# A change to a kernel

A Trainium2 kernel in raw Bass. Each change is traced through the code before it is run; then its result is given, and at the end why.

## The inputs

From the reference program:

~~~python
D_MODEL = 2048
BATCH = 1
SEQ = 256
DEPTH = 1
FOX_HEADS = 8
FOX_HEAD_DIM = 128
FOX_WIDTH = FOX_HEADS * FOX_HEAD_DIM
SWA_Q_HEADS = 16
SWA_KV_HEADS = 2
SWA_HEAD_DIM = 64
SWA_WIDTH = SWA_Q_HEADS * SWA_HEAD_DIM
SWA_KV_WIDTH = SWA_KV_HEADS * SWA_HEAD_DIM
WINDOW = 128
Q_BLOCK = 128
ROPE_THETA = 10000.0
PLE_DIM = 256
NORM_EPS = 1e-6
SPLIT_SIZES = (
    FOX_WIDTH,
    FOX_WIDTH,
    FOX_WIDTH,
    FOX_WIDTH,
    FOX_HEADS,
    SWA_WIDTH,
    SWA_KV_WIDTH,
    SWA_KV_WIDTH,
    SWA_WIDTH,
    D_MODEL,
    D_MODEL,
)
N_IN = sum(SPLIT_SIZES)
kernel_name = "fox_swa_sink_gated_hybrid"
_drawn_inputs = setup_inputs
def setup_inputs(seed: int = 0) -> dict:
    key = jax.random.key(seed)
    ks = jax.random.split(key, 16)
    f32 = jnp.float32
    x = jax.random.normal(ks[0], (BATCH, SEQ, D_MODEL), f32)
    p = jax.random.normal(ks[1], (DEPTH, BATCH, SEQ, PLE_DIM), f32)
    offset = jax.random.randint(ks[2], (BATCH, 1), 0, 1024, dtype=jnp.int32)
    positions = (offset + jnp.arange(SEQ, dtype=jnp.int32)[None, :]).astype(jnp.int32)
    pre_norm_g = 1.0 + 0.05 * jax.random.normal(ks[3], (DEPTH, D_MODEL), f32)
    w_in = jax.random.normal(ks[4], (DEPTH, D_MODEL, N_IN), f32) * D_MODEL ** -0.5
    b_forget = jax.random.uniform(ks[5], (DEPTH, FOX_HEADS), f32, 1.0, 4.0)
    sinks = 0.5 * jax.random.normal(ks[6], (DEPTH, SWA_Q_HEADS), f32)
    w_o_fox = jax.random.normal(ks[7], (DEPTH, FOX_WIDTH, D_MODEL), f32) * FOX_WIDTH ** -0.5
    w_o_swa = jax.random.normal(ks[8], (DEPTH, SWA_WIDTH, D_MODEL), f32) * SWA_WIDTH ** -0.5
    w_out = jax.random.normal(ks[9], (DEPTH, D_MODEL, D_MODEL), f32) * D_MODEL ** -0.5
    post_norm_g = 1.0 + 0.05 * jax.random.normal(ks[10], (DEPTH, D_MODEL), f32)
    w_ple = jax.random.normal(ks[11], (DEPTH, PLE_DIM, D_MODEL), f32) * PLE_DIM ** -0.5
    w_ple_gate = jax.random.normal(ks[12], (DEPTH, D_MODEL, D_MODEL), f32) * D_MODEL ** -0.5
    return {"x": x, "p": p, "positions": positions, "pre_norm_g": pre_norm_g, "w_in": w_in,
            "b_forget": b_forget, "sinks": sinks, "w_o_fox": w_o_fox, "w_o_swa": w_o_swa,
            "w_out": w_out, "post_norm_g": post_norm_g, "w_ple": w_ple, "w_ple_gate": w_ple_gate}
def setup_inputs(seed=0):
    import zlib
    import numpy as np
    out = dict(_drawn_inputs(seed))
    spreads = {}
    factors = {'sinks': 6.554}
    for name, (base, spread) in spreads.items():
        noise = np.random.default_rng([zlib.crc32(name.encode()), seed]).standard_normal(out[name].shape)
        drawn = base * np.exp(spread * noise) if base else spread * noise
        out[name] = __import__('jax').numpy.asarray(drawn.astype(out[name].dtype))
    for name, factor in factors.items():
        out[name] = (out[name] * factor).astype(out[name].dtype)
    return out
~~~

## The kernel

This version passes the check below. Parts that the changes do not touch are left out, as marked.

~~~python
from contextlib import ExitStack
import numpy as np
import concourse.bass as bass
from concourse import mybir
F32 = mybir.dt.float32
F32R = mybir.dt.float32r
I32 = mybir.dt.int32
ACT = mybir.ActivationFunctionType
ALU = mybir.AluOpType
AX = mybir.AxisListType
P = 128
D_MODEL, SEQ = 2048, 256
FOX_HEADS, FOX_DIM = 8, 128
FOX_WIDTH = FOX_HEADS * FOX_DIM
SWA_HEADS, SWA_KV, SWA_DIM = 16, 2, 64
SWA_WIDTH = SWA_HEADS * SWA_DIM
KV_WIDTH = SWA_KV * SWA_DIM
GROUP = SWA_HEADS // SWA_KV
PLE_DIM = 256
EPS = 1e-6
ROPE_THETA = 10000.0
HALF = SWA_DIM // 2
MASKED = -1e30
NT = SEQ // P
KT = D_MODEL // P
N = 512
UK = 2
RING = 4
NC = D_MODEL // N
UPC = KT // UK
UPO = FOX_WIDTH // P // UK
_SIZES = (FOX_WIDTH,) * 4 + (FOX_HEADS, SWA_WIDTH, KV_WIDTH, KV_WIDTH, SWA_WIDTH, D_MODEL, D_MODEL)
C_QA, C_KA, C_VA, C_ZA, C_F, C_QB, C_KB, C_VB, C_ZB, C_GA, C_GB = np.cumsum((0,) + _SIZES[:-1]).tolist()
KVF = 2 * KV_WIDTH + FOX_HEADS
CHUNKS = [("kvf", 0, C_KB), ("qb", 0, C_QB), ("qb", 1, C_QB + N), ("zb", 0, C_ZB), ("zb", 1, C_ZB + N)]
# ... lines 36 to 38 left out
NCH = len(CHUNKS)
U_MIX = NCH * UPC
MIX_UNITS = 2 * UPC + 2 * UPO
E0, E1 = 1, NC - 1
U_E0 = U_MIX + NC * MIX_UNITS
U_OUT = U_E0 + E0
U_E1 = U_OUT + NC * UPC
U_GATE = U_E1 + E1
U_END = U_GATE + NC * UPC
G_MIX = NCH
G_E0 = G_MIX + 4 * NC
G_OUT = G_E0 + E0
G_E1 = G_OUT + NC
G_GATE = G_E1 + E1
HEADS = SWA_HEADS + FOX_HEADS
SCORES_AT = [5 * UPC + 2 * h for h in range(SWA_HEADS)] + [72, 76, 80, 84, 101, 103, 105, 107]
HEAD_AT = {u: h for h, u in enumerate(SCORES_AT)}
DECAY_AT = 14
BIAS_AT = 22
T_USES = [(12, "kbT", 0), (20, "qbT", 0), (21, "qbT", 1), (28, "qbT", 2), (29, "qbT", 3), (31, "pT", 0),
# ... lines 59 to 64 left out
T_INDEX = {use[1:]: i for i, use in enumerate(T_USES)}
T_AT = {}
for _u in T_USES:
    T_AT.setdefault(_u[0], []).append(_u[1:])
T_MIX = len(T_USES)
T_XN = T_MIX + 2 * NC
# ... lines 71 to 73 left out
ROUND = 12582912.0
PI_BELOW = 3.1415925
def build(nc, x, p, positions, pre_norm_g, w_in, b_forget, sinks, w_o_fox, w_o_swa, w_out, post_norm_g,
          w_ple, w_ple_gate, inv_freq, out):
    ctx = ExitStack()
    def sb(name, shape, dt=F32, stack=ctx):
        return stack.enter_context(nc.sbuf_tensor(name, shape, dt))
    def sem(name):
        return ctx.enter_context(nc.semaphore(name))
    with ctx:
# ... lines 84 to 91 left out
        g1T = sb("g1T", [P, KT])
        sumsq = sb("sumsq", [P, NT])
        rms = sb("rms", [P, 5, NT])
        sumsq2 = sb("sumsq2", [P, NC, NT])
        rms2 = sb("rms2", [P, 3, NT])
        with ExitStack() as early:
            x_in = sb("x_in", [P, NT, D_MODEL], stack=early)
# ... lines 99 to 101 left out
            x_new = sb("x_new", [P, NT, D_MODEL], stack=late)
# ... lines 103 to 133 left out
        sg = sb("sg", [P, 2, NT, N])
# ... lines 135 to 137 left out
        g2_sb = sb("g2_sb", [P, D_MODEL])
        decay_rows = probsT[0:FOX_HEADS, 0, :]
        acc = [ctx.enter_context(nc.psum_tensor(f"acc{i}", [P, NT, N], F32)) for i in range(2)]
        tp = [ctx.enter_context(nc.psum_tensor(f"tp{i}", [P, N], F32)) for i in range(2)]
        sc = ctx.enter_context(nc.psum_tensor("sc", [P, N], F32))
        ov = ctx.enter_context(nc.psum_tensor("ov", [P, N], F32))
        four = [tp[0], tp[1], sc, ov]
        w_loaded = [sem(f"w_loaded{i}") for i in range(RING)]
        hi_ready, lo_ready, unit_done = sem("hi_ready"), sem("lo_ready"), sem("unit_done")
        acc_out = [sem("acc_out0"), sem("acc_out1")]
        t_done = sem("t_done")
        t_out = [sem("t_out0"), sem("t_out1")]
        x_loaded = [sem(f"x_loaded{i}") for i in range(4)]
        g1_loaded, pos_loaded, small_loaded, p_loaded = sem("g1_loaded"), sem("pos_loaded"), sem("small_loaded"), sem("p_loaded")
        late_loaded = [sem("x_res_loaded"), sem("g2_loaded")]
        ident_ready, masks_ready, const_ready = sem("ident_ready"), sem("masks_ready"), sem("const_ready")
# ... lines 154 to 166 left out
        merged_ready = sem("merged_ready")
        sq_ready = sem("sq_ready")
# ... lines 169 to 171 left out
        decay_dram = nc.dram_tensor("decay_dram", (FOX_HEADS, 3 * P), F32, kind="Internal").ap()
        x_v = x.rearrange("b (t p) d -> p (b t) d", p=P)
# ... lines 174 to 180 left out
        def width(u):
            return KVF if isinstance(u, int) and u < UPC else N
        def loaded(slot, turn_):
            if isinstance(turn_, int) and turn_ < UPC // RING:
                return 32 * (turn_ + 1)
            return turn_ * 16 + 16 + 16 * (UPC // RING)
        def t_bank(i):
            return tp[i % 2]
        def left(eng, g):
            eng.wait_ge(acc_out[g % 2], g // 2 + 1)
        def t_left(eng, i):
            eng.wait_ge(t_out[i % 2], i // 2 + 1)
        block = ctx.enter_context(nc.Block())
        @block.sync
        def _(sp):
            def load(u, slot, view, k, cols):
                count = sp.lower_val(u - RING + 1)
                dma = sp.dma_start(w_st[:, slot, :, :], view[:, k:k + UK, cols])
                dma.wait_op(lo_ready, count, "sem-ge")
                dma.then_inc(w_loaded[slot], 16)
            for t in range(NT):
                sp.dma_start(x_in[:, t, 0:N], x_v[:, t, 0:N]).then_inc(x_loaded[0], 16)
            for u in range(UPC):
                if u >= RING:
                    sp.wait_ge(lo_ready, u - RING + 1)
                s, k = u % RING, UK * u
                sp.dma_start(w_st[:, s, :, 0:2 * KV_WIDTH],
                             w_in_v[:, k:k + UK, C_KB:C_KB + 2 * KV_WIDTH]).then_inc(w_loaded[s], 16)
                sp.dma_start(w_st[:, s, :, 2 * KV_WIDTH:KVF],
                             w_in_v[:, k:k + UK, C_F:C_F + FOX_HEADS]).then_inc(w_loaded[s], 16)
                if u < 3:
                    for t in range(NT):
                        cols = slice((u + 1) * N, (u + 2) * N)
                        sp.dma_start(x_in[:, t, cols], x_v[:, t, cols]).then_inc(x_loaded[u + 1], 16)
            for c in range(1, NCH):
                for j in range(UPC):
                    load(c * UPC + j, j % RING, w_in_v, UK * j, slice(CHUNKS[c][2], CHUNKS[c][2] + N))
            with sp.Fori(0, NC) as i:
                u = i * MIX_UNITS + U_MIX
                for j in range(UPC):
                    load(u + j, j % RING, w_in_v, UK * j, bass.ds(i * N + C_GA, N))
                for j in range(UPC):
                    load(u + (UPC + j), j % RING, w_in_v, UK * j, bass.ds(i * N + C_GB, N))
                for j in range(UPO):
                    load(u + (2 * UPC + j), j % RING, swa_v, UK * j, bass.ds(i * N, N))
                for j in range(UPO):
                    load(u + (2 * UPC + UPO + j), j % RING, fox_v, UK * j, bass.ds(i * N, N))
            for n in range(E0):
                load(U_E0 + n, (U_E0 + n) % RING, ple_w, 0, slice(n * N, (n + 1) * N))
            with sp.Fori(0, NC) as i:
                u = i * UPC + U_OUT
                for j in range(UPC):
                    load(u + j, (U_OUT + j) % RING, out_w, UK * j, bass.ds(i * N, N))
                    if j == UPC - 2:
                        sp.dma_start(x_res[:, :, bass.ds(i * N, N)], x_v[:, :, bass.ds(i * N, N)]).then_inc(late_loaded[0], 16)
                        sp.dma_start(g2_sb[:, bass.ds(i * N, N)],
                                     post_norm_g[0, bass.ds(i * N, N)].partition_broadcast(P)).then_inc(late_loaded[1], 16)
            for n in range(E1):
                load(U_E1 + n, (U_E1 + n) % RING, ple_w, 0, slice((E0 + n) * N, (E0 + n + 1) * N))
            with sp.Fori(0, NC) as i:
                u = i * UPC + U_GATE
                for j in range(UPC):
                    load(u + j, j % RING, gate_w, UK * j, bass.ds(i * N, N))
            sp.wait_ge(result_ready, NC)
            sp.dma_start(out_v[:, :, (NC - 1) * N:], sg[:, (NC - 1) % 2, :, :]).then_inc(stored[(NC - 1) % 2], 16)
            for s in stored:
                sp.wait_ge(s, 16 * NC // 2)
        @block.gpsimd
        def _(pool):
# ... lines 250 to 274 left out
            for c in range(3):
# ... lines 276 to 299 left out
                if c:
                    pool.tensor_tensor(rot[:, :, :], rtmp[:, :, :], rot[:, :, :], ALU.add).then_inc(rope_done, 1)
                else:
                    for kv in range(SWA_KV):
# ... lines 304 to 310 left out
            pool.tensor_tensor(rms2[:, 2, :], rms2[:, 0, :], rms2[:, 1, :], ALU.pow).then_inc(pow2_ready, 1)
        @block.scalar
        def _(act):
            act.dma_start(pos_i[:, :], positions).then_inc(pos_loaded, 16)
            act.dma_start(inv_sb[:, :], inv_freq.partition_broadcast(P)).then_inc(pos_loaded, 16)
            act.dma_start(g1T[:, :], pre_norm_g).then_inc(g1_loaded, 16)
            act.dma_start(bf_sb[:, :], b_forget[0].partition_broadcast(P)).then_inc(small_loaded, 16)
            act.dma_start(sink_sb[:, :], sinks[0].partition_broadcast(P)).then_inc(small_loaded, 16)
            act.dma_start(p_in[:, :, :], p.rearrange("a b (t p) d -> p (a b t) d", p=P)).then_inc(p_loaded, 16)
            act.wait_ge(angle_ready, 1)
            act.activation(trig[:, 0:2, :, :], ang[:, :, :, :], ACT.Sin).then_inc(trig_ready, 1)
            def w_high(u, slot, turn_):
                act.wait_ge(w_loaded[slot], loaded(slot, turn_))
                if not isinstance(u, int) or u >= RING:
                    act.wait_ge(unit_done, u - RING + 1)
                w = width(u)
                act.activation(w_hi[:, slot, :, 0:w], w_st[:, slot, :, 0:w], ACT.Copy).then_inc(hi_ready, 1)
            def x_high(j):
                act.wait_ge(xT_done, j + 1)
                for k in range(2):
                    r_ = act.activation(hT_hi[:, 2 * j + k, :], four[j % 4][:, k * SEQ:(k + 1) * SEQ], ACT.Copy,
                                        scale=g1T[:, 2 * j + k:2 * j + k + 1])
                r_.then_inc(hT_hi_ready, 1)
            def evacuate(c):
                what, g, _ = CHUNKS[c]
                a = acc[c % 2]
                act.wait_ge(unit_done, UPC * (c + 1))
                if what == "kvf":
                    act.wait_ge(r_ready, 1)
# ... lines 340 to 366 left out
            def exps(h):
                act.wait_ge(neg_max, h + 1)
                b = probs[:, h % 2, :]
                for t, cols in ((0, slice(0, P)), (1, slice(P, 3 * P))):
                    r_ = act.activation(b[:, cols], b[:, cols], ACT.Exp, bias=row[:, 1, h, t:t + 1],
                                        accum_out=row[:, 2, h, t:t + 1])
                if h < SWA_HEADS:
                    r_ = act.activation(row[:, 3, h, :], row[:, 1, h, :], ACT.Exp, bias=sink_sb[:, h:h + 1])
                r_.then_inc(exp_done, 1)
# ... lines 376 to 390 left out
                    act.activation(dst[:, 2 * n:2 * n + 2, :], src[:, :].rearrange("p (k s) -> p k s", s=SEQ),
                                   ACT.Copy, scale=scale).then_inc(t_out[i % 2], 1)
            def after(u):
                if u < 4:
                    x_high(u + 4)
                if u in (1, 2):
                    t = u - 1
                    act.activation((sza, szb)[t][:, :, :], x_in[:, t, :].rearrange("p (a n) -> p a n", a=NT), ACT.Square,
                                   accum_out=sumsq[:, t:t + 1]).then_inc(sumsq_ready, 1)
                if u % UPC == UPC - 1 and u < U_MIX:
                    evacuate(u // UPC)
                if u == 8:
                    act.wait_ge(f_step, 3)
                    act.activation(fg[:, 2, :, :], fg[:, 1, :, :], ACT.Exp, scale=-1.0).then_inc(f_exp, 1)
                if u == 9:
                    act.wait_ge(f_one, 1)
                    act.activation(fg[:, 3, :, :], fg[:, 2, :, :], ACT.Ln).then_inc(f_ln, 1)
                if u == DECAY_AT:
                    act.wait_ge(decay_done, 1)
                    act.activation(decay_rows, sc[0:FOX_HEADS, 0:3 * P], ACT.Copy).then_inc(decay_copied, 1)
                if u == DECAY_AT + 1:
                    act.wait_ge(decay_copied, 1)
                    act.dma_start(decay_dram[:, :], decay_rows).then_inc(decay_stored, 16)
                if u == DECAY_AT + 3:
                    act.wait_ge(decay_stored, 16)
                    act.dma_start(bias[:, :, :], decay_dram.partition_broadcast(P)).then_inc(decay_spread, 16)
                if u - 1 in HEAD_AT:
                    exps(HEAD_AT[u - 1])
                for use in T_AT.get(u, ()):
                    copy_out(*use)
            def gate_tanh(slot_g):
                for t in range(NT):
                    r_ = act.activation(sg[:, slot_g, t, :], acc[(G_MIX + slot_g) % 2][:, t, :], ACT.Tanh,
                                        scale=rms[:, 3, t:t + 1])
                r_.then_inc(acc_out[(G_MIX + slot_g) % 2], 1)
            def merged_high(i, s):
                n = T_MIX + s
                act.wait_ge(t_done, i * 2 + (n + 1))
                act.activation(mT_hi[:, bass.ds(i * 4 + 2 * s, 2), :] if not isinstance(i, int) else mT_hi[:, 4 * i + 2 * s:4 * i + 2 * s + 2, :],
                               t_bank(n)[:, :].rearrange("p (k s) -> p k s", s=SEQ), ACT.Copy, scale=0.5).then_inc(hi_part, 1)
            def mix(i):
                u = i * MIX_UNITS + U_MIX
                turn_ = i * (MIX_UNITS // RING) + (U_MIX // RING)
                for j in range(MIX_UNITS):
                    w_high(u + (j + RING), j % RING, turn_ + (j // RING + 1))
                    if isinstance(i, int):
                        after(u + j)
                    if not isinstance(i, int) and j == 1:
                        for s in range(2):
                            merged_high(i - 1, s)
                    if j in (UPC - 1, 2 * UPC - 1):
                        which = j // UPC
                        act.wait_ge(unit_done, u + (j + 1))
                        gate_tanh(which)
            for u in range(RING):
                if u == 0:
                    act.wait_ge(g1_loaded, 16)
                x_high(u)
                w_high(u, u, 0)
            for u in range(U_MIX):
                w_high(u + RING, u % RING, u // RING + 1)
                after(u)
            mix(0)
            with act.Fori(1, NC) as i:
                mix(i)
            def last_tanh(n):
                g = G_GATE + n
                act.wait_ge(unit_done, U_GATE + UPC * (n + 1))
                if n >= 2:
                    act.wait_ge(stored[n % 2], 16 * (n // 2))
                act.activation(sg[:, n % 2, :, :], acc[g % 2][:, :, :], ACT.Tanh, scale=0.5).then_inc(acc_out[g % 2], 1)
            for u in range(U_E0, U_END):
                if u + RING < U_END:
                    w_high(u + RING, u % RING, u // RING + 1)
                if u < U_OUT or U_E1 <= u < U_GATE:
                    n = u - U_E0 if u < U_OUT else E0 + u - U_E1
                    g = G_E0 + n if n < E0 else G_E1 + n - E0
                    act.wait_ge(unit_done, u + 1)
                    act.activation(ple[:, :, n * N:(n + 1) * N], acc[g % 2][:, :, :], ACT.Copy, scale=0.5).then_inc(acc_out[g % 2], 1)
                if u == U_OUT - 1:
                    for s in range(2):
                        merged_high(NC - 1, s)
                if U_OUT <= u < U_E1 and (u - U_OUT) % UPC == UPC - 1:
                    n = (u - U_OUT) // UPC
                    act.wait_ge(unit_done, u + 1)
                    for t in range(NT):
                        r_ = act.activation(sg[:, 0, t, :], acc[(G_OUT + n) % 2][:, t, :], ACT.Square,
                                            accum_out=sumsq2[:, n, t:t + 1])
                    r_.then_inc(sq_ready, 1)
                for j in XN_AT.get(u, ()):
                    i = T_XN + j
                    act.wait_ge(t_done, i + 1)
                    act.activation(hT_hi[:, 2 * j:2 * j + 2, :], t_bank(i)[:, :].rearrange("p (k s) -> p k s", s=SEQ),
# ... lines 484 to 486 left out
                if u >= U_GATE + UPC and (u - U_GATE) % UPC == 1:
                    n = (u - U_GATE) // UPC - 1
                    act.wait_ge(result_ready, n + 1)
                    act.dma_start(out_v[:, :, n * N:(n + 1) * N], sg[:, n % 2, :, :]).then_inc(stored[n % 2], 16)
        @block.vector
        def _(dve):
# ... lines 493 to 504 left out
            dve.wait_ge(angle_step, 3)
            dve.tensor_scalar(turn[:, :, :, :], turn[:, :, :, :], ROUND, -ROUND, ALU.add, ALU.add).then_inc(angle_step, 1)
            for n, part in enumerate((TWO_PI_1, TWO_PI_2, TWO_PI_3)):
                dve.wait_ge(angle_step, 4 + n)
# ... lines 509 to 516 left out
            def w_low(u, slot):
                dve.wait_ge(hi_ready, u + 1)
                w = width(u)
                dve.tensor_tensor(w_lo[:, slot, :, 0:w], w_st[:, slot, :, 0:w], w_hi[:, slot, :, 0:w].bitcast(F32),
                                  ALU.subtract).then_inc(lo_ready, 1)
            def x_low(j):
                dve.wait_ge(hT_hi_ready, j + 1)
                for k in range(2):
                    kk = 2 * j + k
                    r_ = dve.scalar_tensor_tensor(out=hT_lo[:, kk, :], in0=four[j % 4][:, k * SEQ:(k + 1) * SEQ],
                                                  scalar=g1T[:, kk:kk + 1], in1=hT_hi[:, kk, :].bitcast(F32),
                                                  op0=ALU.mult, op1=ALU.subtract)
                r_.then_inc(hT_ready, 1)
            def split_low(dst_lo, dst_hi, n_hi, i, scale=1.0):
                dve.wait_ge(hi_part, n_hi)
                w = dst_hi.shape[1] * SEQ
                dve.scalar_tensor_tensor(out=dst_lo, in0=t_bank(i)[:, 0:w].rearrange("p (k s) -> p k s", s=SEQ), scalar=scale,
                                         in1=dst_hi.bitcast(F32), op0=ALU.mult, op1=ALU.subtract).then_inc(t_out[i % 2], 1)
            def silu(c):
                what, g, _ = CHUNKS[c]
                n = [i for i, x_ in enumerate(CHUNKS) if x_[0] in ("zb", "za")].index(c)
                v = (szb if what == "zb" else sza)[:, :, g * N:(g + 1) * N]
                dve.wait_ge(z_tanh, n + 1)
                dve.scalar_tensor_tensor(out=v, in0=v, scalar=1.0, in1=acc[c % 2][:, :, :], op0=ALU.add,
                                         op1=ALU.mult).then_inc(acc_out[c % 2], 1)
# ... lines 542 to 556 left out
            def denominators(h):
                dve.wait_ge(exp_done, h + 1)
                which = 2
                if h < SWA_HEADS:
                    dve.tensor_tensor(row[:, 4, h, :], row[:, 2, h, :], row[:, 3, h, :], ALU.add).then_inc(den_ready, 1)
                    dve.wait_ge(den_ready, h + 1)
                    which = 4
                dve.reciprocal(row[:, 5, h, :], row[:, which, h, :]).then_inc(rec_ready, 1)
                dve.wait_ge(rec_ready, h + 1)
                dve.tensor_tensor(row[:, 5, h, :], row[:, 5, h, :], rms[:, 3, :], ALU.mult).then_inc(inv_ready, 1)
            def gated_values(h):
                fox = h >= SWA_HEADS
# ... lines 569 to 582 left out
                r_.then_inc(y_ready, 1)
            splits = [use[1:] for use in T_USES if use[1] in ("y", "pT")]
            def after(u):
                if u < 4:
                    x_low(u + 4)
                if u == 3:
                    dve.wait_ge(sumsq_ready, 2)
                    dve.tensor_scalar(rms[:, 0, :], sumsq[:, :], 1.0 / D_MODEL, EPS, ALU.mult, ALU.add).then_inc(ms_ready, 1)
                if u == 5:
                    dve.wait_ge(pow_ready, 1)
                    dve.tensor_scalar(rms[:, 3, :], rms[:, 2, :], 0.5, None, ALU.mult)
                    dve.tensor_scalar(rms[:, 4, :], rms[:, 2, :], FOX_DIM ** -0.5, None, ALU.mult).then_inc(r_ready, 1)
                if u == UPC - 1:
                    left(dve, 0)
                    dve.wait_ge(small_loaded, 32)
                    for t in range(NT):
                        r_ = dve.tensor_tensor(fg[:, 0, t, :], fg[:, 0, t, :], bf_sb[:, :], ALU.add)
                    r_.then_inc(f_step, 1)
                    dve.wait_ge(f_step, 1)
                    dve.tensor_scalar(fg[:, 1, :, :], fg[:, 0, :, :], -1.0, None, ALU.mult).then_inc(f_step, 1)
                    dve.wait_ge(f_step, 2)
                    dve.tensor_tensor(fg[:, 1, :, :], fg[:, 0, :, :], fg[:, 1, :, :], ALU.max).then_inc(f_step, 1)
                    dve.tensor_scalar(log_f[:, :, :], fg[:, 0, :, :], 0.0, None, ALU.min).then_inc(f_step, 1)
                if u == 8:
                    dve.wait_ge(f_exp, 1)
                    dve.tensor_scalar(fg[:, 2, :, :], fg[:, 2, :, :], 1.0, None, ALU.add).then_inc(f_one, 1)
                if u == 10:
                    dve.wait_ge(f_ln, 1)
                    dve.wait_ge(f_step, 4)
                    dve.tensor_tensor(log_f[:, :, :], log_f[:, :, :], fg[:, 3, :, :], ALU.subtract).then_inc(log_f_ready, 1)
                if u == BIAS_AT:
                    dve.wait_ge(decay_spread, 16)
                    dve.wait_ge(masks_ready, 7)
                    dve.tensor_tensor(bias[:, :, :], bias[:, :, :], mask[:, 0:1, :].to_broadcast([P, FOX_HEADS, 3 * P]),
                                      ALU.add).then_inc(bias_ready, 1)
                if u in HEAD_AT:
                    softmax_max(HEAD_AT[u])
                if u - 2 in HEAD_AT:
                    denominators(HEAD_AT[u - 2])
                if u - 3 in HEAD_AT:
                    gated_values(HEAD_AT[u - 3])
                for what, n in T_AT.get(u, ()):
                    if what in ("y", "pT"):
                        i = T_INDEX[(what, n)]
                        hi, lo = (pT_hi[:, :, :], pT_lo[:, :, :]) if what == "pT" else (yT_hi[:, n:n + 1, :], yT_lo[:, n:n + 1, :])
                        split_low(lo, hi, splits.index((what, n)) + 1, i)
                if u % UPC == UPC - 1 and u < U_MIX and CHUNKS[u // UPC][0] in ("zb", "za"):
                    silu(u // UPC)
            def merged_low(i, s):
                n = T_MIX + s
                if isinstance(i, int):
                    lo, hi = (m[:, 4 * i + 2 * s:4 * i + 2 * s + 2, :] for m in (mT_lo, mT_hi))
                else:
                    lo, hi = (m[:, bass.ds(i * 4 + 2 * s, 2), :] for m in (mT_lo, mT_hi))
                split_low(lo, hi, i * 2 + (len(splits) + s + 1), n, 0.5)
            def mix(i):
                u = i * MIX_UNITS + U_MIX
                for j in range(MIX_UNITS):
                    w_low(u + (j + RING), j % RING)
                    if isinstance(i, int):
                        after(u + j)
                    if not isinstance(i, int) and j == 1:
                        for s in range(2):
                            merged_low(i - 1, s)
                    for g, last in ((1, 2 * UPC + UPO - 1), (0, MIX_UNITS - 1)):
                        if j == last:
                            n = (G_MIX + g) // 2 + 1
                            dve.wait_ge(unit_done, u + (j + 1))
                            dve.wait_ge(acc_out[(G_MIX + g) % 2], i * 2 + n)
                            bank = (G_MIX + 3 - g) % 2
                            dve.scalar_tensor_tensor(out=sg[:, g, :, :], in0=sg[:, g, :, :], scalar=1.0, in1=acc[bank][:, :, :],
                                                     op0=ALU.add, op1=ALU.mult).then_inc(acc_out[bank], 1)
                    if j == MIX_UNITS - 1:
                        for g in (2, 3):
                            dve.wait_ge(acc_out[(G_MIX + g) % 2], i * 2 + ((G_MIX + g) // 2 + 1))
                        dve.tensor_tensor(sg[:, 0, :, :], sg[:, 0, :, :], sg[:, 1, :, :], ALU.add).then_inc(merged_ready, 1)
            for u in range(RING):
                x_low(u)
                w_low(u, u)
            for u in range(U_MIX):
                w_low(u + RING, u % RING)
                after(u)
            mix(0)
            with dve.Fori(1, NC) as i:
                mix(i)
            def x_piece(j):
                cols = slice(2 * P * j, 2 * P * (j + 1))
                for t in range(NT):
                    r_ = dve.scalar_tensor_tensor(out=x_new[:, t, cols], in0=x_new[:, t, cols], scalar=rms2[:, 2, t:t + 1],
                                                  in1=x_res[:, t, cols], op0=ALU.mult, op1=ALU.add)
                r_.then_inc(xn_ready, 1)
            for u in range(U_E0, U_END):
# ... lines 675 to 679 left out
                if U_OUT <= u < U_E1 and (u - U_OUT) % UPC == UPC - 1:
                    n = (u - U_OUT) // UPC
                    g = G_OUT + n
                    dve.wait_ge(late_loaded[1], 16 * (n + 1))
                    dve.wait_ge(sq_ready, n + 1)
                    for t in range(NT):
                        r_ = dve.tensor_tensor(x_new[:, t, n * N:(n + 1) * N], acc[g % 2][:, t, :], g2_sb[:, n * N:(n + 1) * N],
                                               ALU.mult)
                    r_.then_inc(acc_out[g % 2], 1)
                if u == U_E1 - 1:
                    dve.tensor_reduce(rms2[:, 0, :], sumsq2[:, :, :].rearrange("p n t -> p t n"), AX.X, ALU.add).then_inc(ms2_step, 1)
                    dve.wait_ge(ms2_step, 1)
                    dve.tensor_scalar(rms2[:, 0, :], rms2[:, 0, :], 1.0 / D_MODEL, EPS, ALU.mult, ALU.add).then_inc(ms2_step, 1)
                    dve.wait_ge(pow2_ready, 1)
                    dve.wait_ge(late_loaded[0], 16 * NC)
                    left(dve, G_OUT + NC - 2)
                    left(dve, G_OUT + NC - 1)
                    x_piece(0)
                    x_piece(1)
                for j in XN_AT.get(u, ()):
                    i = T_XN + j
                    split_low(hT_lo[:, 2 * j:2 * j + 2, :], hT_hi[:, 2 * j:2 * j + 2, :],
                              len(splits) + 2 * NC + j + 1, i)
                if U_GATE - 2 <= u < U_GATE + UPC - 4:
                    x_piece(u - U_GATE + 4)
                if u >= U_GATE and (u - U_GATE) % UPC == UPC - 1:
                    n = (u - U_GATE) // UPC
                    cols = slice(n * N, (n + 1) * N)
# ... lines 708 to 711 left out
                    dve.scalar_tensor_tensor(out=v, in0=v, scalar=1.0, in1=ple[:, :, cols], op0=ALU.add,
                                             op1=ALU.mult).then_inc(gate_step, 1)
                    dve.wait_ge(gate_step, n + 1)
                    dve.tensor_tensor(v, v, x_new[:, :, cols], ALU.add).then_inc(result_ready, 1)
        @block.tensor
        def _(pe):
            def x_transposes(j):
                if j >= 4:
                    pe.wait_ge(hT_ready, j - 3)
                pe.wait_ge(x_loaded[j // 2], 32)
                for k in range(2):
                    for t in range(NT):
                        r_ = pe.transpose(four[j % 4][:, (2 * k + t) * P:(2 * k + t + 1) * P],
                                          x_in[:, t, (2 * j + k) * P:(2 * j + k + 1) * P], ident[:, :])
                r_.then_inc(xT_done, 1)
            def unit(u, slot, bank, lhs_hi, lhs_lo, k0, first, last, w=N):
                pe.wait_ge(lo_ready, u + 1)
                for k in range(UK):
                    for t in range(NT):
                        hi = lhs_hi[:, k0 + k, t * P:(t + 1) * P]
                        lo = lhs_lo[:, k0 + k, t * P:(t + 1) * P]
                        o = bank[:, t, 0:w]
                        pe.matmul(o, hi, w_hi[:, slot, k, 0:w], start=(first and k == 0), stop=False)
                        pe.matmul(o, hi, w_lo[:, slot, k, 0:w], start=False, stop=False)
                        r_ = pe.matmul(o, lo, w_hi[:, slot, k, 0:w], start=False, stop=(last and k == UK - 1))
                r_.then_inc(unit_done, 1)
            def transposes(what, n):
                i = T_INDEX[(what, n)]
# ... lines 740 to 760 left out
            def decay():
                pe.wait_ge(log_f_ready, 1)
                pe.wait_ge(masks_ready, 7)
                pe.matmul(sc[0:FOX_HEADS, 0:3 * P], log_f[:, 0, :], tri[:, :], start=True, stop=False)
                pe.matmul(sc[0:FOX_HEADS, 2 * P:3 * P], log_f[:, 1, :], tri[:, 0:P], start=False,
                          stop=True).then_inc(decay_done, 1)
# ... lines 767 to 798 left out
                pe.matmul(ov[:, d:2 * d], pT[:, P:2 * P], v[:, 0, c:c + d], start=True, stop=False)
                pe.matmul(ov[:, d:2 * d], pT[:, 2 * P:3 * P], v[:, 1, c:c + d], start=False, stop=True).then_inc(pv_done, 1)
            def after(u):
                if u < 4:
                    x_transposes(u + 4)
                if u == DECAY_AT:
                    decay()
                if u - 3 in HEAD_AT:
                    values(HEAD_AT[u - 3])
                if u in HEAD_AT:
                    scores(HEAD_AT[u])
                for use in T_AT.get(u, ()):
                    transposes(*use)
            def group_start(g_slot, uses):
                pe.wait_ge(acc_out[g_slot], uses)
            pe.wait_ge(ident_ready, 1)
            for j in range(4):
                x_transposes(j)
            for u in range(U_MIX):
                c, j = u // UPC, u % UPC
# ... lines 819 to 822 left out
                unit(u, u % RING, acc[c % 2], hT_hi, hT_lo, UK * j, j == 0, j == UPC - 1, width(u))
                after(u)
            def merged_transposes(i):
                pe.wait_ge(merged_ready, i + 1)
                for s in range(2):
                    n = T_MIX + s
                    pe.wait_ge(t_out[n % 2], i + n // 2)
                    for k in range(2):
                        for t in range(NT):
                            r_ = pe.transpose(t_bank(n)[:, (2 * k + t) * P:(2 * k + t + 1) * P],
                                              sg[:, 0, t, (2 * s + k) * P:(2 * s + k + 1) * P], ident[:, :])
                    r_.then_inc(t_done, 1)
            def mix(i):
                u = i * MIX_UNITS + U_MIX
                for j in range(MIX_UNITS):
                    if j < 2 * UPC:
                        g, jj, n_units, k_off, hi, lo = j // UPC, j % UPC, UPC, 0, hT_hi, hT_lo
                    else:
                        g, jj, n_units = 2 + (j - 2 * UPC) // UPO, (j - 2 * UPC) % UPO, UPO
                        k_off, hi, lo = 8 * (g - 2), yT_hi, yT_lo
                        if isinstance(i, int) and jj == 0:
                            t_left(pe, T_INDEX[("y", SWA_HEADS // 2 - 1 if g == 2 else SWA_HEADS // 2 + FOX_HEADS - 1)])
                    if jj == 0:
                        group_start((G_MIX + g) % 2, i * 2 + (G_MIX + g) // 2)
                    unit(u + j, j % RING, acc[(G_MIX + g) % 2], hi, lo, k_off + UK * jj, jj == 0, jj == n_units - 1)
                    if isinstance(i, int):
                        after(u + j)
                    elif j == 1:
                        merged_transposes(i - 1)
# ... lines 852 to 858 left out
            with pe.Fori(0, NC // 2) as i:
                for half in range(2):
                    u = i * (2 * UPC) + (U_OUT + half * UPC)
                    g = G_OUT + half
                    group_start(g % 2, i + g // 2)
                    for j in range(UPC):
                        if half == 0 and j == UPC - 2:
                            for n in (T_XN - 2, T_XN - 1):
                                t_left(pe, n)
                        unit(u + j, (U_OUT + j) % RING, acc[g % 2], mT_hi, mT_lo, UK * j, j == 0, j == UPC - 1)
            def x_new_transposes(j):
                i = T_XN + j
                pe.wait_ge(xn_ready, j + 1)
                pe.wait_ge(t_out[i % 2], i // 2)
                for k in range(2):
                    for t in range(NT):
                        r_ = pe.transpose(t_bank(i)[:, (2 * k + t) * P:(2 * k + t + 1) * P],
                                          x_new[:, t, (2 * j + k) * P:(2 * j + k + 1) * P], ident[:, :])
                r_.then_inc(t_done, 1)
            for n in range(E1):
                group_start((G_E1 + n) % 2, (G_E1 + n) // 2)
                unit(U_E1 + n, (U_E1 + n) % RING, acc[(G_E1 + n) % 2], pT_hi, pT_lo, 0, True, True)
            x_new_transposes(0)
            x_new_transposes(1)
            group_start(G_GATE % 2, G_GATE // 2)
            for j in range(UPC):
                t_left(pe, T_XN + j)
# ... lines 886 to 890 left out
                group_start(g % 2, g // 2)
                for j in range(UPC):
                    unit(U_GATE + n * UPC + j, j % RING, acc[g % 2], hT_hi, hT_lo, UK * j, j == 0, j == UPC - 1)
XN_AT = {U_GATE - 1: (0, 1)}
for _j in range(2, UPC):
    XN_AT[U_GATE + _j - 2] = (_j,)
_INS = ["x", "p", "positions", "pre_norm_g", "w_in", "b_forget", "sinks", "w_o_fox", "w_o_swa", "w_out",
        "post_norm_g", "w_ple", "w_ple_gate"]
def kernel(**inputs):
    import concourse.bacc as bacc
    from concourse.bass_utils import run_bass_kernel_spmd
    nc = bacc.Bacc("TRN2", target_bir_lowering=False, num_devices=1)
    arrays = {f"in_{n}": np.ascontiguousarray(inputs[n]) for n in _INS}
    for n in ("in_positions", "in_pre_norm_g"):
        arrays[n] = np.ascontiguousarray(arrays[n].reshape(-1, P).T)
    arrays["in_inv_freq"] = np.float32(ROPE_THETA) ** (-np.arange(HALF, dtype=np.float32) / np.float32(HALF))
    args = [nc.dram_tensor(n, a.shape, mybir.dt.from_np(a.dtype), kind="ExternalInput").ap() for n, a in arrays.items()]
    out = nc.dram_tensor("out_y", (1, SEQ, D_MODEL), F32, kind="ExternalOutput").ap()
    build(nc, *args, out)
    r = run_bass_kernel_spmd(nc, [arrays], core_ids=[0])
    return r.results[0]["out_y"]
~~~

## The check

Each version is built for the chip and then run in the instruction-level simulator with its race detector on. The run must end, and the outputs must be finite and agree with the reference within bounds. A version can fail by a data race, a semaphore race, a deadlock, NaN or inf, wrong values, a read of memory that it has not written, or a refusal by the build. The simulator fills memory that was never written with NaN and refuses most reads of bytes that still belong to an earlier tile.

## Change 1, to the kernel above

~~~diff
--- before.py
+++ after.py
@@ -147,7 +147,7 @@
         acc_out = [sem("acc_out0"), sem("acc_out1")]
         t_done = sem("t_done")
         t_out = [sem("t_out0"), sem("t_out1")]
-        x_loaded = [sem(f"x_loaded{i}") for i in range(4)]
+        x_loaded = [sem(f"x_loaded{i}") for i in range(UPC)]
         g1_loaded, pos_loaded, small_loaded, p_loaded = sem("g1_loaded"), sem("pos_loaded"), sem("small_loaded"), sem("p_loaded")
         late_loaded = [sem("x_res_loaded"), sem("g2_loaded")]
         ident_ready, masks_ready, const_ready = sem("ident_ready"), sem("masks_ready"), sem("const_ready")
@@ -198,9 +198,9 @@
                 dma = sp.dma_start(w_st[:, slot, :, :], view[:, k:k + UK, cols])
                 dma.wait_op(lo_ready, count, "sem-ge")
                 dma.then_inc(w_loaded[slot], 16)
-            for t in range(NT):
-                sp.dma_start(x_in[:, t, 0:N], x_v[:, t, 0:N]).then_inc(x_loaded[0], 16)
             for u in range(UPC):
+                cols = slice(u * UK * P, (u + 1) * UK * P)
+                sp.dma_start(x_in[:, :, cols], x_v[:, :, cols]).then_inc(x_loaded[u], 16)
                 if u >= RING:
                     sp.wait_ge(lo_ready, u - RING + 1)
                 s, k = u % RING, UK * u
@@ -208,10 +208,6 @@
                              w_in_v[:, k:k + UK, C_KB:C_KB + 2 * KV_WIDTH]).then_inc(w_loaded[s], 16)
                 sp.dma_start(w_st[:, s, :, 2 * KV_WIDTH:KVF],
                              w_in_v[:, k:k + UK, C_F:C_F + FOX_HEADS]).then_inc(w_loaded[s], 16)
-                if u < 3:
-                    for t in range(NT):
-                        cols = slice((u + 1) * N, (u + 2) * N)
-                        sp.dma_start(x_in[:, t, cols], x_v[:, t, cols]).then_inc(x_loaded[u + 1], 16)
             for c in range(1, NCH):
                 for j in range(UPC):
                     load(c * UPC + j, j % RING, w_in_v, UK * j, slice(CHUNKS[c][2], CHUNKS[c][2] + N))
@@ -311,9 +307,9 @@
             pool.tensor_tensor(rms2[:, 2, :], rms2[:, 0, :], rms2[:, 1, :], ALU.pow).then_inc(pow2_ready, 1)
         @block.scalar
         def _(act):
+            act.dma_start(g1T[:, :], pre_norm_g).then_inc(g1_loaded, 16)
             act.dma_start(pos_i[:, :], positions).then_inc(pos_loaded, 16)
             act.dma_start(inv_sb[:, :], inv_freq.partition_broadcast(P)).then_inc(pos_loaded, 16)
-            act.dma_start(g1T[:, :], pre_norm_g).then_inc(g1_loaded, 16)
             act.dma_start(bf_sb[:, :], b_forget[0].partition_broadcast(P)).then_inc(small_loaded, 16)
             act.dma_start(sink_sb[:, :], sinks[0].partition_broadcast(P)).then_inc(small_loaded, 16)
             act.dma_start(p_in[:, :, :], p.rearrange("a b (t p) d -> p (a b t) d", p=P)).then_inc(p_loaded, 16)
@@ -391,10 +387,10 @@
                     act.activation(dst[:, 2 * n:2 * n + 2, :], src[:, :].rearrange("p (k s) -> p k s", s=SEQ),
                                    ACT.Copy, scale=scale).then_inc(t_out[i % 2], 1)
             def after(u):
-                if u < 4:
-                    x_high(u + 4)
-                if u in (1, 2):
-                    t = u - 1
+                if u in (4, 5):
+                    t = u - 4
+                    for x_part in x_loaded:
+                        act.wait_ge(x_part, 16)
                     act.activation((sza, szb)[t][:, :, :], x_in[:, t, :].rearrange("p (a n) -> p a n", a=NT), ACT.Square,
                                    accum_out=sumsq[:, t:t + 1]).then_inc(sumsq_ready, 1)
                 if u % UPC == UPC - 1 and u < U_MIX:
@@ -445,9 +441,12 @@
             for u in range(RING):
                 if u == 0:
                     act.wait_ge(g1_loaded, 16)
-                x_high(u)
+                if u < 2:
+                    x_high(u)
                 w_high(u, u, 0)
             for u in range(U_MIX):
+                if u < UPC - 2:
+                    x_high(u + 2)
                 w_high(u + RING, u % RING, u // RING + 1)
                 after(u)
             mix(0)
@@ -474,10 +473,10 @@
                     n = (u - U_OUT) // UPC
                     act.wait_ge(unit_done, u + 1)
                     for t in range(NT):
-                        r_ = act.activation(sg[:, 0, t, :], acc[(G_OUT + n) % 2][:, t, :], ACT.Square,
-                                            accum_out=sumsq2[:, n, t:t + 1])
-                    r_.then_inc(sq_ready, 1)
-                for j in XN_AT.get(u, ()):
+                        act.activation(sg[:, 0, t, :], acc[(G_OUT + n) % 2][:, t, :], ACT.Square,
+                                       accum_out=sumsq2[:, n, t:t + 1]).then_inc(sq_ready, 1)
+                if U_GATE - 2 <= u < U_GATE + UPC - 2:
+                    j = u - U_GATE + 2
                     i = T_XN + j
                     act.wait_ge(t_done, i + 1)
                     act.activation(hT_hi[:, 2 * j:2 * j + 2, :], t_bank(i)[:, :].rearrange("p (k s) -> p k s", s=SEQ),
@@ -583,12 +582,10 @@
                 r_.then_inc(y_ready, 1)
             splits = [use[1:] for use in T_USES if use[1] in ("y", "pT")]
             def after(u):
-                if u < 4:
-                    x_low(u + 4)
-                if u == 3:
+                if u == 5:
                     dve.wait_ge(sumsq_ready, 2)
                     dve.tensor_scalar(rms[:, 0, :], sumsq[:, :], 1.0 / D_MODEL, EPS, ALU.mult, ALU.add).then_inc(ms_ready, 1)
-                if u == 5:
+                if u == 6:
                     dve.wait_ge(pow_ready, 1)
                     dve.tensor_scalar(rms[:, 3, :], rms[:, 2, :], 0.5, None, ALU.mult)
                     dve.tensor_scalar(rms[:, 4, :], rms[:, 2, :], FOX_DIM ** -0.5, None, ALU.mult).then_inc(r_ready, 1)
@@ -638,12 +635,6 @@
             def mix(i):
                 u = i * MIX_UNITS + U_MIX
                 for j in range(MIX_UNITS):
-                    w_low(u + (j + RING), j % RING)
-                    if isinstance(i, int):
-                        after(u + j)
-                    if not isinstance(i, int) and j == 1:
-                        for s in range(2):
-                            merged_low(i - 1, s)
                     for g, last in ((1, 2 * UPC + UPO - 1), (0, MIX_UNITS - 1)):
                         if j == last:
                             n = (G_MIX + g) // 2 + 1
@@ -655,11 +646,23 @@
                     if j == MIX_UNITS - 1:
                         for g in (2, 3):
                             dve.wait_ge(acc_out[(G_MIX + g) % 2], i * 2 + ((G_MIX + g) // 2 + 1))
-                        dve.tensor_tensor(sg[:, 0, :, :], sg[:, 0, :, :], sg[:, 1, :, :], ALU.add).then_inc(merged_ready, 1)
+                        for s in range(2):
+                            half = slice(s * N // 2, (s + 1) * N // 2)
+                            dve.tensor_tensor(sg[:, 0, :, half], sg[:, 0, :, half], sg[:, 1, :, half],
+                                              ALU.add).then_inc(merged_ready, 1)
+                    w_low(u + (j + RING), j % RING)
+                    if isinstance(i, int):
+                        after(u + j)
+                    if not isinstance(i, int) and j == 1:
+                        for s in range(2):
+                            merged_low(i - 1, s)
             for u in range(RING):
-                x_low(u)
+                if u < 2:
+                    x_low(u)
                 w_low(u, u)
             for u in range(U_MIX):
+                if u < UPC - 2:
+                    x_low(u + 2)
                 w_low(u + RING, u % RING)
                 after(u)
             mix(0)
@@ -681,8 +684,8 @@
                     n = (u - U_OUT) // UPC
                     g = G_OUT + n
                     dve.wait_ge(late_loaded[1], 16 * (n + 1))
-                    dve.wait_ge(sq_ready, n + 1)
                     for t in range(NT):
+                        dve.wait_ge(sq_ready, NT * n + t + 1)
                         r_ = dve.tensor_tensor(x_new[:, t, n * N:(n + 1) * N], acc[g % 2][:, t, :], g2_sb[:, n * N:(n + 1) * N],
                                                ALU.mult)
                     r_.then_inc(acc_out[g % 2], 1)
@@ -696,12 +699,13 @@
                     left(dve, G_OUT + NC - 1)
                     x_piece(0)
                     x_piece(1)
-                for j in XN_AT.get(u, ()):
+                if U_GATE - 2 <= u < U_GATE + UPC - 2:
+                    j = u - U_GATE + 2
                     i = T_XN + j
                     split_low(hT_lo[:, 2 * j:2 * j + 2, :], hT_hi[:, 2 * j:2 * j + 2, :],
                               len(splits) + 2 * NC + j + 1, i)
-                if U_GATE - 2 <= u < U_GATE + UPC - 4:
-                    x_piece(u - U_GATE + 4)
+                if U_GATE - 3 <= u < U_GATE + UPC - 5:
+                    x_piece(u - U_GATE + 5)
                 if u >= U_GATE and (u - U_GATE) % UPC == UPC - 1:
                     n = (u - U_GATE) // UPC
                     cols = slice(n * N, (n + 1) * N)
@@ -718,7 +722,7 @@
             def x_transposes(j):
                 if j >= 4:
                     pe.wait_ge(hT_ready, j - 3)
-                pe.wait_ge(x_loaded[j // 2], 32)
+                pe.wait_ge(x_loaded[j], 16)
                 for k in range(2):
                     for t in range(NT):
                         r_ = pe.transpose(four[j % 4][:, (2 * k + t) * P:(2 * k + t + 1) * P],
@@ -799,8 +803,8 @@
                 pe.matmul(ov[:, d:2 * d], pT[:, P:2 * P], v[:, 0, c:c + d], start=True, stop=False)
                 pe.matmul(ov[:, d:2 * d], pT[:, 2 * P:3 * P], v[:, 1, c:c + d], start=False, stop=True).then_inc(pv_done, 1)
             def after(u):
-                if u < 4:
-                    x_transposes(u + 4)
+                if u < UPC - 2:
+                    x_transposes(u + 2)
                 if u == DECAY_AT:
                     decay()
                 if u - 3 in HEAD_AT:
@@ -812,7 +816,7 @@
             def group_start(g_slot, uses):
                 pe.wait_ge(acc_out[g_slot], uses)
             pe.wait_ge(ident_ready, 1)
-            for j in range(4):
+            for j in range(2):
                 x_transposes(j)
             for u in range(U_MIX):
                 c, j = u // UPC, u % UPC
@@ -823,8 +827,8 @@
                 unit(u, u % RING, acc[c % 2], hT_hi, hT_lo, UK * j, j == 0, j == UPC - 1, width(u))
                 after(u)
             def merged_transposes(i):
-                pe.wait_ge(merged_ready, i + 1)
                 for s in range(2):
+                    pe.wait_ge(merged_ready, i * 2 + (s + 1))
                     n = T_MIX + s
                     pe.wait_ge(t_out[n % 2], i + n // 2)
                     for k in range(2):
@@ -878,8 +882,8 @@
             for n in range(E1):
                 group_start((G_E1 + n) % 2, (G_E1 + n) // 2)
                 unit(U_E1 + n, (U_E1 + n) % RING, acc[(G_E1 + n) % 2], pT_hi, pT_lo, 0, True, True)
-            x_new_transposes(0)
-            x_new_transposes(1)
+                if U_E1 + n >= U_GATE - 2:
+                    x_new_transposes(U_E1 + n - U_GATE + 2)
             group_start(G_GATE % 2, G_GATE // 2)
             for j in range(UPC):
                 t_left(pe, T_XN + j)
@@ -891,9 +895,6 @@
                 group_start(g % 2, g // 2)
                 for j in range(UPC):
                     unit(U_GATE + n * UPC + j, j % RING, acc[g % 2], hT_hi, hT_lo, UK * j, j == 0, j == UPC - 1)
-XN_AT = {U_GATE - 1: (0, 1)}
-for _j in range(2, UPC):
-    XN_AT[U_GATE + _j - 2] = (_j,)
 _INS = ["x", "p", "positions", "pre_norm_g", "w_in", "b_forget", "sinks", "w_o_fox", "w_o_swa", "w_out",
         "post_norm_g", "w_ple", "w_ple_gate"]
 def kernel(**inputs):
~~~

### Trace

1. Hunks in order.
 - `x_loaded` grows from 4 to 8 semaphores. SP loads `x_in` in eight 256-column DMAs covering both t.
 - The `g1T` DMA moves to the front of ACT's queue.
 - ACT `after`: `x_high` leaves, and the Squares move from u 1,2 to 4,5 behind eight `x_loaded` waits.
 - ACT start: `x_high(0..1)`, then `x_high(u+2)` in the loop.
 - ACT output norm: `sq_ready` is raised once per t.
 - ACT gate: `XN_AT` becomes `j = u - U_GATE + 2`.
 - DVE `after`: `x_low` leaves, mean square at u 5, `rms` 3/4 at u 6.
 - DVE `mix`: gating moves before `w_low`, and the add becomes two halves, each raising `merged_ready`.
 - DVE start mirrors ACT. DVE waits for `sq_ready` per t. `x_piece` moves one unit earlier.
 - PE: `x_transposes` wait on `x_loaded[j]`, two before the loop, then u+2. `merged_transposes` wait per half. `x_new_transposes(0)` and `(1)` move into the E1 loop. `XN_AT` is deleted.

2. Constants. UPC=8, UPO=4, NC=4, MIX_UNITS=24. CHUNKS shows five entries, with a tail left out. Eight fox chunks make NCH 13. That agrees with `SCORES_AT` ending at 107 and mix(0) still running `after`. So U_MIX=104, U_E0=200, U_OUT=201, U_E1=233, U_GATE=236, U_END=268, G_MIX=13, G_OUT=30, G_E1=34, G_GATE=37.

3. Do the x loads cover `x_in`, and are their waits exact? `cols` for u is 256u..256u+256, and u=7 ends at 2048. Transposes of j read (2j)*128..(2j+2)*128, the same columns. One DMA raises each semaphore by 16, and 16 is the full count. Both operands are [128, 2, 256] with dim 0 as partitions. Closed by `pe.wait_ge(x_loaded[j], 16)`.

4. Can SP stall the start? x 0..4 are issued before any wait. x5 follows lo_ready>=1, x6 >=2, x7 >=3. DVE's prologue gives lo_ready 1..4 and needs only x_low(0), x_low(1) and w_high(0..3). ACT's prologue asks xT_done 1 and 2, which PE supplies with its two leading transposes. No cycle.

5. First units. PE: T0, T1, unit 0, T2, unit 1, T3, unit 2, T4 (hT_ready>=1), and so on to unit 5, T7 (hT_ready>=4). ACT at u=0: x_high(2) waits xT_done>=3, after unit 0. Unit 0 needs lo_ready 1 and hT 0, both from the prologue. Middle, u=3: x_high(5) waits xT_done 6, which PE issues after unit 3. Unit 3 needs lo_ready 4 and hT_ready 4, and x_low(3) ran at DVE u=1. Last, u=5: x_high(7) waits xT_done 8, after unit 5; hT 5 came at u=3. PE's pre-unit wait is left out. T4 formerly came after unit 0, so any wait before that unit was at most 4, and a per-unit form fits.

6. Do the transpose banks collide? T4 rewrites `four[0]` after hT_ready>=1, raised by x_low(0). x_low(0) itself waits for `hT_hi_ready`, so ACT, DVE and PE take turns on the bank. T5 to T7 repeat this on the other three. Later use of `tp[0]` at u=12 follows x_low(4), needed by unit 4. `sc` at u=14 follows `log_f_ready`, raised at DVE u=10, after x_low(6). Closed.

7. Squares at ACT u 4,5 read all of `x_in`. Is every byte landed? The loop over `x_loaded` waits 16 on all eight, and step 4 shows x7 needs only lo_ready 3. The scratch outputs `sza`/`szb` receive real data from chunk 3 on, at u=31. `x_new`, which may lie over `x_in`, is first written at u=208, far behind. Other late allocations are left out.

8. Statistics chain. DVE u=5 waits sumsq_ready 2, raised at ACT u=5 after w_high(9), which needs unit_done 6. Unit 5 needs nothing beyond DVE's w_low(5) and x_low(5), both earlier. DVE u=6 waits `pow_ready` from Pool. ACT's evacuate(0) at u=7 waits r_ready 1, now raised at u=6, still ahead. `g1T` is guarded by `g1_loaded`, and DVE reaches it through `hT_hi_ready`.

9. DVE `mix` reorder: can gating before `w_low` starve PE? At i=0, j=19 it waits unit_done 124. Unit 123 needs w_low(123), done at j=15. It also waits acc_out[0]>=8, which is group 14's tanh at ACT j=15. Then bank 15%2=1 is read and acc_out[1] goes to 8. At j=23 it waits unit_done 128; w_low(127) ran at j=19. acc_out[1]>=7 holds. Afterwards it waits for 8 and 9, its own releases. `after(123)` now follows the wait for unit 123, and the SWA splits that unit 123 needs precede PE's `t_left` at j=16. The fox splits needed at j=20 cannot depend on a later DVE step than before. Middle i=2, j=19: the target is acc_out[0]>=12, and group 14+8=22 gives 22//2+1=12. Last i=3: w_low(203) at j=23 needs ACT w_high(203), unit_done 200, satisfied. Closed.

10. `merged_ready`. Two raises per turn give 2i+1 and 2i+2. PE waits `i * 2 + (s + 1)`; the call with i-1 at i=1 gives 1 and 2, and after the last mix 7 and 8. Half s is columns 256s..256s+256, and transposes of s read (2s+k)*128, the same columns. All raises come from DVE in order. Does ACT's next tanh overwrite `sg` under a reader? gate_tanh(0) waits unit_done u+8, and PE's transposes sit after j=1, behind both adds. Closed.

11. `sq_ready`. ACT raises 2n+t+1; DVE waits `NT * n + t + 1`: n=0 gives 1,2 and n=3 gives 7,8. While DVE reads t=0, ACT may read t=1 of the same tensor. The Trainium skill's PSUM page says two engines collide on a shared bank and quadrant, reads included. `acc` holds 2*512 fp32 = 4096 bytes, and t=0 and t=1 are different 2 KiB banks. The release comes after both waits. The final reduction of `sumsq2` follows value 8.

12. Gate entry. PE: unit 233, unit 234, XT(0), unit 235, XT(1). XT(0) waits xn_ready 1 from DVE u=232. ACT at u=234 does w_high(238) with unit_done 235, the ple copy with unit_done 235, then waits for XT(0), which follows unit 234. Unit 235 (group 36) waits acc_out[0]>=18, raised by ACT's ple copy at u=233. At u=235 j=1 is met likewise. From 236, j=2..7 match the deleted table exactly. PE's lines 886-890 are left out, but the old schedule for j>=2 is unchanged.

13. `x_piece` runs at u=233..238 with arguments 2..7: all six, once each. XT(2) waits xn_ready 3, given at u=233. The residual and `rms2` waits are at u=232, before. Overwriting `hT_hi` at u=234 is behind every mix unit, by unit_done. The `hi_part` count still rises in j order, DVE waiting per j. The uses of `XN_AT` that are printed are both replaced; the omitted gaps (484-486, 675-679, 886-890) have the size of the tanh, `w_low`/`merged_low` and unit loops.

14. Weighing. No printed place yields a race, cycle or wrong count. The riskiest new access is DVE reading `acc[g % 2][:, 0, :]` while ACT squares t=1, closed by the two t halves lying in different banks together with `dve.wait_ge(sq_ready, NT * n + t + 1)`. Residual risk lies in omitted lines: PE's wait before each unit, and late allocations. The forecast is a pass.

Verdict before the run: it passes the check (chance of passing: 90 in 100).

### Result

The version passed the check.

## Why change 1 passed

A near version failed with a data race:

~~~text
PsumBankConflict: PSUM bank conflict (core 0): DVE READ(acc0) and the earlier Activation READ(acc0) both use PSUM bank 0, partitions 0-31, and nothing orders them: the earlier instruction is Activation instruction #417 and engine DVE is only synchronized with Activation instructions through #416.
Prior Instruction I-1512 : ACT Activation wait:S[unit_done]>=209 out=[dt.float32@sg_set:[[2048, 128], [1, 512]], dt.float32@sumsq2_set:[[8, 128], [1, 1]]] in=[dt.float32@acc0_set:[[1024, 128], [1, 512]], 0, 1, 0] func=ActivationFunctionType.Square 
[cut]
~~~

From that version to this one:

~~~diff
--- before.py
+++ after.py
@@ -474,7 +474,6 @@
                     act.wait_ge(unit_done, u + 1)
                     for t in range(NT):
-                        r_ = act.activation(sg[:, 0, t, :], acc[(G_OUT + n) % 2][:, t, :], ACT.Square,
-                                            accum_out=sumsq2[:, n, t:t + 1])
-                    r_.then_inc(sq_ready, 1)
+                        act.activation(sg[:, 0, t, :], acc[(G_OUT + n) % 2][:, t, :], ACT.Square,
+                                       accum_out=sumsq2[:, n, t:t + 1]).then_inc(sq_ready, 1)
                 if U_GATE - 2 <= u < U_GATE + UPC - 2:
                     j = u - U_GATE + 2
@@ -686,10 +685,10 @@
                     g = G_OUT + n
                     dve.wait_ge(late_loaded[1], 16 * (n + 1))
-                    dve.wait_ge(unit_done, u + 1)
-                    dve.tensor_tensor(x_new[:, :, n * N:(n + 1) * N], acc[g % 2][:, :, :],
-                                      g2_sb[:, n * N:(n + 1) * N].unsqueeze(1).to_broadcast([P, NT, N]),
-                                      ALU.mult).then_inc(acc_out[g % 2], 1)
+                    for t in range(NT):
+                        dve.wait_ge(sq_ready, NT * n + t + 1)
+                        r_ = dve.tensor_tensor(x_new[:, t, n * N:(n + 1) * N], acc[g % 2][:, t, :], g2_sb[:, n * N:(n + 1) * N],
+                                               ALU.mult)
+                    r_.then_inc(acc_out[g % 2], 1)
                 if u == U_E1 - 1:
-                    dve.wait_ge(sq_ready, NC)
                     dve.tensor_reduce(rms2[:, 0, :], sumsq2[:, :, :].rearrange("p n t -> p t n"), AX.X, ALU.add).then_inc(ms2_step, 1)
                     dve.wait_ge(ms2_step, 1)
@@ -867,6 +866,4 @@
                     g = G_OUT + half
                     group_start(g % 2, i + g // 2)
-                    if half == 1:
-                        pe.wait_ge(sq_ready, i * 2 + 1)
                     for j in range(UPC):
                         if half == 0 and j == UPC - 2:
@@ -883,5 +880,4 @@
                                           x_new[:, t, (2 * j + k) * P:(2 * j + k + 1) * P], ident[:, :])
                 r_.then_inc(t_done, 1)
-            pe.wait_ge(sq_ready, NC)
             for n in range(E1):
                 group_start((G_E1 + n) % 2, (G_E1 + n) // 2)
~~~

At the output norm, ACT squares `acc[(G_OUT + n) % 2]` while DVE multiplies the same accumulator by `g2_sb`. Both only read, but the Trainium skill's PSUM page says that two engines on one bank and quadrant collide, reads included. The checker enforces that rule too.

Here each Square ends in `.then_inc(sq_ready, 1)`, and DVE runs `dve.wait_ge(sq_ready, NT * n + t + 1)` before touching half t: values 1 and 2 for n=0, 7 and 8 for n=3. Each half is 512 fp32, one 2 KiB bank. DVE on t=0 can therefore overlap ACT only on t=1, in another bank. `acc_out` rises after both halves, so PE cannot restart the bank under a Square.

The near version had DVE wait only for `dve.wait_ge(unit_done, u + 1)`, the event ACT also waits for, and read both halves in one instruction. The message shows that: a Square waiting `unit_done` >= 209 (u=208, n=0) on `acc0`, a DVE read of bank 0, and DVE synchronised only through Activation #416, one short of #417. In the printed diff the per-t waits replace it.

The other moves keep their order: one `x_loaded` semaphore per 256-column DMA, two `merged_ready` raises per turn, and `x_new_transposes` after units 234 and 235.

The trace in hindsight. The forecast was right. Step 11 decided it: counts 2n+t+1, separate 2 KiB banks and the release after both waits, exactly where the near version broke. Step 5 inferred the form of PE's wait before each unit, and step 13 guessed the contents of omitted gaps from their size; steps 7 and 12 also leaned on left-out allocations and PE lines. The pass settles these doubts for the checker: no race, cycle or bad value came from them. Chip behaviour was not run.

To carry over. When two engines read one PSUM accumulator, check that the second waits for the first engine's own completion count for that bank, not merely for the matmul that filled it. If the waits are split per half, confirm that the halves lie in different banks.
